# A change to a kernel

A Trainium2 kernel in Tile for eight cores. Each change is traced through the code before it is run; then its result is given, and at the end why.

## The inputs

From the reference program:

~~~python
D_MODEL = 1024
BATCH = 1
SEQ = 1024
DEPTH = 1
GRID_W = 64
CTX_LEN = 256
FF_HALF = 2816
F_GROUPS = 4
F_GROUP_DIM = 128
F_WIDTH = F_GROUPS * F_GROUP_DIM
M_HEADS = 4
M_HEAD_DIM = 256
M_WIDTH = M_HEADS * M_HEAD_DIM
CONV_K = 3
CHUNK = 128
N_ADA = 9
EPS = 1e-6
COL_F = 0
COL_Q = COL_F + F_WIDTH
COL_K = COL_Q + M_WIDTH
COL_V = COL_K + M_WIDTH
COL_O = COL_V + M_WIDTH
COL_GATES = COL_O + M_WIDTH
COL_BR = COL_GATES + 4 * M_HEADS
IN_WIDTH = COL_BR + 2 * D_MODEL
kernel_name = "hybrid_fourier_mlstm_dit_layer"
_drawn_inputs = setup_float32
def setup_float32(seed: int = 0) -> dict:
    key = jax.random.key(0)
    ks = jax.random.split(key, 20)
    nrm = lambda k, shape, s: jax.random.normal(k, shape, jnp.float32) * s
    D = D_MODEL
    b_in = nrm(ks[10], (DEPTH, IN_WIDTH), 0.02)
    f_bias = jnp.linspace(3.0, 6.0, M_HEADS, dtype=jnp.float32)
    b_in = b_in.at[:, COL_GATES + M_HEADS:COL_GATES + 2 * M_HEADS].add(f_bias)
    b_in = b_in.at[:, COL_GATES + 3 * M_HEADS:COL_GATES + 4 * M_HEADS].add(f_bias)
    return {
        "x": nrm(ks[0], (BATCH, SEQ, D), 1.0),
        "c": nrm(ks[1], (BATCH, D), 1.0),
        "ctx": nrm(ks[2], (BATCH, CTX_LEN, D), 1.0),
        "c_ctx": nrm(ks[3], (D,), 1.0),
        "w_ada": nrm(ks[4], (DEPTH, D, N_ADA * D), D ** -0.5),
        "b_ada": nrm(ks[5], (DEPTH, N_ADA * D), 0.02),
        "norm_g": 1.0 + nrm(ks[6], (DEPTH, 6, D), 0.05),
        "w13_a": nrm(ks[7], (DEPTH, D, 2 * FF_HALF), D ** -0.5),
        "w2_a": nrm(ks[8], (DEPTH, FF_HALF, D), FF_HALF ** -0.5),
        "w_in": nrm(ks[9], (DEPTH, D, IN_WIDTH), D ** -0.5),
        "b_in": b_in,
        "conv_w": nrm(ks[11], (DEPTH, CONV_K, 2 * M_WIDTH), CONV_K ** -0.5),
        "conv_b": nrm(ks[12], (DEPTH, 2 * M_WIDTH), 0.02),
        "head_g": 1.0 + nrm(ks[13], (DEPTH, M_WIDTH), 0.05),
        "w_four": nrm(ks[14], (DEPTH, F_WIDTH, D), F_WIDTH ** -0.5),
        "w_mproj": nrm(ks[15], (DEPTH, M_WIDTH, D), M_WIDTH ** -0.5),
        "w_out": nrm(ks[16], (DEPTH, D, D), D ** -0.5),
        "w13_b": nrm(ks[17], (DEPTH, D, 2 * FF_HALF), D ** -0.5),
        "w2_b": nrm(ks[18], (DEPTH, FF_HALF, D), FF_HALF ** -0.5),
    }
def setup_float32(seed=0):
    import zlib
    import numpy as np
    out = dict(_drawn_inputs(seed))
    spreads = {}
    factors = {'ctx': 3.633, 'conv_b': 8.0, 'head_g': 3.81}
    for name, (base, spread) in spreads.items():
        noise = np.random.default_rng([zlib.crc32(name.encode()), seed]).standard_normal(out[name].shape)
        drawn = base * np.exp(spread * noise) if base else spread * noise
        out[name] = __import__('jax').numpy.asarray(drawn.astype(out[name].dtype))
    for name, factor in factors.items():
        out[name] = (out[name] * factor).astype(out[name].dtype)
    return out
def setup_inputs():
    return {k: jnp.asarray(v).astype(jnp.bfloat16) for k, v in setup_float32(0).items()}
~~~

## The kernel

This version passes the check below. Parts that the changes do not touch are left out, as marked.

~~~python
import contextlib
import numpy as np
import ml_dtypes
import concourse.bass as bass
from concourse import mybir
from concourse.libnrt import PhysicalAddress, get_dma_mask_from_physical, logical_to_physical_core_id
from concourse.kernels.custom_comms.operand import DstId, remote_transfer
BF = mybir.dt.bfloat16
F32 = mybir.dt.float32
AF = mybir.ActivationFunctionType
AL = mybir.AluOpType
RG = [list(range(8))]
EPS = 1e-6
def input_shard_spec():
    return {}
def _consts():
# ... lines 17 to 20 left out
    cs = np.stack([np.cos(ang), np.sin(ang)]) / np.sqrt(128.0)
# ... lines 22 to 32 left out
    sel3 = np.zeros((84, 20), np.float32)
# ... lines 34 to 39 left out
def _swap(tc, src, dst):
    with tc.collective(replica_groups=RG, shared_outs=[dst], sems=2) as cc:
        pas = cc.remote_sem_update_broadcast(cc.sems[1]).ins
        for arm in tc.SwitchCoreId([mybir.EngineType.Pool], n=512):
            pd = _phys(arm, (arm.logical % 8) ^ 1)
            free = get_dma_mask_from_physical(arm.pa.phys, pd)
            pa = PhysicalAddress.from_phys(pd)
# ... lines 47 to 51 left out
def kernel(tc, ins, outs):
    nc = tc.nc
    V, S, PE, G, SY = nc.vector, nc.scalar, nc.tensor, nc.gpsimd, nc.sync
    pid = nc.partition_id(engines=[mybir.EngineType.SP, mybir.EngineType.Activation, mybir.EngineType.Pool])
    head = pid // 2
    half = pid % 2
    other = head * 2 + 1 - half
    c_identb, c_cs, c_tm, c_f32, c_sel3, c_msk = _consts()
    d_msk = nc.inline_tensor(c_msk, name="c_msk")
    d_identb = nc.inline_tensor(c_identb, name="c_identb")
    d_cs = nc.inline_tensor(c_cs, name="c_cs")
    d_tm = nc.inline_tensor(c_tm, name="c_tm")
    d_sel3 = nc.inline_tensor(c_sel3, name="c_sel3")
    d_f32 = nc.inline_tensor(c_f32, name="c_f32")
    x, ctx, w_in, b_in = ins["x"], ins["ctx"], ins["w_in"], ins["b_in"]
    out = outs[0]
    ds = bass.ds
    with (
        tc.sbuf_pool(name="sm", bufs=1) as sm,
        tc.sbuf_pool(name="big", bufs=1) as big,
        tc.psum_pool(name="ps", bufs=8) as pp,
        contextlib.ExitStack() as es_,
    ):
        def st(name, shape, dt=F32):
            return sm.tile(shape, dt, name=name)
        def bt(name, shape, off, dt=BF):
            return big.tile(shape, dt, name=name, offset=off)
        def bank(name="pb", dt=F32):
            return pp.tile([128, 512] if dt == F32 else [128, 1024], dt, name=name, tag="b")
# ... lines 81 to 84 left out
                V.tensor_copy(o, i)
            else:
                S.copy(o, i)
# ... lines 88 to 94 stand in the diff
        wada = bt("wada", [128, 8, 1152], RC + 31104)
        wa = ins["w_ada"][0, :, :].rearrange("(k p) f -> p k f", p=128)
        xo = bt("xo", [128, 1024], RC + 5120)
        xc = bt("xc", [64, 1024], RC + 7168)
        xp = bt("xp", [128, 1024], RC + 9216)
        S.dma_start(out=crow[0:8, :], in_=ins["c"][0, :].rearrange("(k p) -> k p", p=128))
        S.dma_start(out=crow[8:16, :], in_=ins["c_ctx"][:].rearrange("(k p) -> k p", p=128))
        SY.dma_start(out=wada[:, :, 0:256], in_=wa[:, :, ds(pid * 256, 256)])
        S.dma_start(out=identb[:], in_=d_identb[:, :])
        SY.dma_start(out=xo[:], in_=x[0, ds(pid * 128, 128), :])
# ... lines 105 to 111 stand in the diff
        wv = ins["w13_a"][0, :, :].rearrange("(k p) f -> p k f", p=128)
        def load13(t, v, f0, fn):
            for e in range(2):
                SY.dma_start(out=t[:, :, e, f0:f0 + fn], in_=v[:, :, ds(half * 1408 + e * 2816 + f0, fn)])
        scr = st("scr", [1, 64], BF)
        scrf = st("scrf", [1, 2])
        ng = [0]
        def gate(src):
            if src.dtype == F32:
                SY.dma_start(out=scrf[:], in_=src)
            else:
                SY.dma_start(out=scr[:, ng[0]:ng[0] + 2], in_=src)
                ng[0] += 2
# ... lines 125 to 130 stand in the diff
        G.memset(halfr[:], 0.5)
        epsc = st("epsc", [128, 1])
        G.memset(epsc[:], EPS)
        ssx = st("ssx", [128, 3])
        G.memset(ssx[:], 1.0)
        gpad = st("gpad", [128, 60])
        G.memset(gpad[:], 0.0)
        mm = st("mm", [128, 2, 11])
        G.memset(mm[:], 0.0)
        arw = st("arw", [84, 128], BF)
        G.memset(arw[:], 0.0)
        nhalf = st("nhalf", [128, 4])
        G.memset(nhalf[:], -0.5)
# ... lines 144 to 149 stand in the diff
        PE.transpose(pT[:, 0:16], csil[:], identb[0:16, 0:16])
        cT = st("cT", [128, 2, 8], BF)
        V.tensor_copy(flat(cT), pT[:, 0:16])
        madd = st("madd", [128, 9, 2])
# ... lines 154 to 160 stand in the diff
                    PE.matmul(pm[:, 2 * b:2 * b + 2], lhsT=wada[:, k, (b0 + b) * 128:(b0 + b + 1) * 128], rhs=cT[:, :, k], start=(k == 0), stop=(k == 7))
            V.tensor_copy(madd[:, b0:b0 + nb, :].rearrange("p a b -> p (a b)"), pm[:, 0:2 * nb])
# ... lines 163 to 175 stand in the diff
        def scvec(name, nsc, ng):
            t = st(name, [128, 8, 2])
            V.scalar_tensor_tensor(t[:], mods[:, nsc * 8:nsc * 8 + 8, :], 1.0, gcol(ng).unsqueeze(2).to_broadcast([128, 8, 2]), AL.add, AL.mult)
            return t
        def gatecol(name, nmod, ng, mul):
            t = st(name, [128, 8, 2])
            V.scalar_tensor_tensor(t[:], mods[:, nmod * 8:nmod * 8 + 8, :], mul, gcol(ng).unsqueeze(2).to_broadcast([128, 8, 2]), AL.mult, AL.mult)
            return t
        scA = scvec("scA", 1, 0)
        gate(mods[0:1, 0, 0:2])
        for f0, fn in ((256, 384), (640, 384), (1024, 384)):
            load13(w13, wv, f0, fn)
        w2a = bt("w2a", [128, 11, 1024], RA + 45056)
# ... lines 189 to 242 stand in the diff
            p = bank("pxt", BF)
            for kk in range(nk):
                k = k0 + kk
                pg = p[:, kk * 320 + 64:kk * 320 + 320].rearrange("p (g s t) -> p s g t", g=2, s=2)
                for (t, n, o) in ((xn[0], 128, pg[:, 0]), (xn[1], 64, p[:, kk * 320:kk * 320 + 64]), (xn[2], 128, pg[:, 1])):
                    PE.transpose(o, t[:, k * 128:(k + 1) * 128], identb[0:n, 0:n])
            for kk in range(nk):
                k = k0 + kk
                for (a, b, wh) in ((64, 320, 0), (0, 64, 1)):
                    o, i_ = uT[:, k, a:b], p[:, kk * 320 + a:kk * 320 + b]
                    if (k + wh) % 2:
                        V.tensor_scalar(o, i_, scA[:, k, wh:wh + 1], mods[:, k, wh:wh + 1], AL.mult, AL.add)
                    else:
                        S.activation(o, i_, AF.Identity, bias=mods[:, k, wh:wh + 1], scale=scA[:, k, wh:wh + 1])
        hT = bt("hT", [128, 11, 320], RC + 18944)
        CG = [(0, 192), (192, 128)]
        def ffn_a_tile(g, m):
            c0, n = CG[g]
            pa, pb = bank("pa"), bank("pbb")
# ... lines 262 to 267 stand in the diff
        yRs = [bt("yR0", [128, 1024], RC + 29056), bt("yR1", [128, 1024], RC + 71232)]
        ySs = [bt("yS0", [128, 1024], RC + 27008), bt("yS1", [128, 1024], RC + 69184)]
# ... lines 270 to 276 stand in the diff
                for k in range(8):
                    PE.transpose(p[:, k * 32:(k + 1) * 32], xc[0:32, k * 128:(k + 1) * 128], identb[0:32, 0:32])
                V.tensor_copy(flat(xTc), p[:, 0:256])
        def rowvec_dg(name, col, dgoff):
            dg = bt("dg" + name, [128, 8, 128], dgoff)
            G.tensor_tensor(dg[:], identb[:].unsqueeze(1).to_broadcast([128, 8, 128]), col[:, :, 0:1].to_broadcast([128, 8, 128]), AL.mult)
            return dg
        def rowvec(name, dg, off):
            r = bt(name, [128, 1024], off)
            for j in range(2):
                p = bank("prv")
                PE.matmul(p[:], lhsT=ones[:], rhs=dg[:, 4 * j:4 * j + 4, :].rearrange("p a b -> p (a b)"), start=True, stop=True)
                copy(r[:, j * 512:(j + 1) * 512], p[:])
            return r
# ... lines 291 to 301 left out
        HS = [slice(0, 512), slice(512, 1024)]
        ownp = [[None, None], [None, None]]
        def mm2a(g, j):
            p = bank("py")
            ownp[g][j] = p
            c0 = 64 + 128 * g
            for m in range(10):
                PE.matmul(p[:], lhsT=hT[:, m, c0:c0 + 128], rhs=w2a[:, m, HS[j]], start=(m == 0), stop=False)
            PE.matmul(p[64:128, :], lhsT=hT[:, 10, c0 + 64:c0 + 128], rhs=w2a[:, 10, HS[j]], start=False, stop=True)
            PE.matmul(p[0:64, :], lhsT=hT[:, 10, c0:c0 + 64], rhs=w2a[:, 10, HS[j]], start=False, stop=False)
            copy(ySs[g][64:128, HS[j]], p[64:128, :])
        def mm2a_send(g):
            _swap(tc, ySs[g][64:128, :], yRs[g][0:64, :])
        def mm2a_add(g):
            for j in range(2):
                PE.matmul(ownp[g][j][0:64, :], lhsT=identb[:, 0:64], rhs=yRs[g][:, HS[j]], start=False, stop=True)
# ... lines 318 to 329 stand in the diff
            V.tensor_tensor(yc0[:], yc0[:], yRc[:], AL.add)
            S.activation(sqc[:], yc0[:], AF.Square)
            V.tensor_tensor(yc0[:], yc0[:], colA[:, :, 1:2].to_broadcast([128, 8, 32]), AL.mult)
            V.tensor_tensor(yc0[:], yc0[:], rstd_cols(sqc, 32, 1.0 / 1024), AL.mult)
            V.tensor_tensor(yc0[:], yc0[:], xTc[:], AL.add)
            S.activation(sqc[:], yc0[:], AF.Square)
        def ctx_chain_b():
            V.tensor_tensor(yc0[:], yc0[:], rstd_cols(sqc, 32, 1.0 / 1024), AL.mult)
# ... lines 338 to 346 stand in the diff
            jk = bt("jk" + name, [n, 1024], joff)
# ... lines 348 to 370 stand in the diff
                for kk in range(4):
                    k = 4 * j + kk
                    s_, b_ = sc[:, k, 0:1], mods[:, shi * 8 + k, 0:1]
                    if kk % 2:
# ... lines 375 to 393 stand in the diff
            p = bank("pog")
            for k in range(8):
                PE.matmul(p[0:64, 0:16], lhsT=u2g[g][:, k, :], rhs=wg[:, k, :], start=(k == 0), stop=(k == 7))
            V.tensor_copy(gsnd[g][:], p[0:64, 0:16])
        uLs = [bt(f"uL{g}", [128, 8, 8, 64], RC + 31104 + 8192 * g) for g in range(2)]
        uC = bt("uC", [128, 8, 8, 32], RC + 47488)
        def gather_c():
            with tc.collective(replica_groups=RG, shared_outs=[uC[:]], sems=1) as cc:
                inc = cc.remote_dma_broadcast_einops(uC[:].rearrange("p r k f -> p r (k f)"), flat(u2C), remote_sem=cc.sems[0], repeat="R p f -> S p R f")
                cc.wait_inc(cc.sems[0], inc, acquire=[uC[:]])
        def gather_u(g):
            gd = gall[64 * g:64 * g + 64, :, :]
            with tc.collective(replica_groups=RG, shared_outs=[uLs[g][:], gd], sems=1) as cc:
                i1 = cc.remote_dma_broadcast_einops(gd, gsnd[g][:], remote_sem=cc.sems[0], repeat="R p f -> S p R f")
# ... lines 408 to 437 stand in the diff
        V.tensor_copy(hpc[:], pT3[:, 0:28])
        bg = st("bg", [128, 16])
        V.tensor_scalar(bg[:], hpc[:, 11:27], 0.5, None, AL.mult)
        wg4 = st("wg4", [128, 8, 4], BF)
        G.tensor_copy(wg4[:], wg[:].rearrange("p k (g h) -> p k g h", h=4)[:, :, :, ds(head, 1)].rearrange("p k g o -> p k (g o)"))
        gb4 = st("gb4", [1, 4], BF)
        G.tensor_copy(gb4[:], gbr[:].rearrange("p (g h) -> p g h", h=4)[:, :, ds(head, 1)].rearrange("p g o -> p (g o)"))
        dgc = bt("dgc", [128, 6, 128], RC + 62912)
        G.tensor_tensor(dgc[:], identb[:].unsqueeze(1).to_broadcast([128, 6, 128]), hpc[:, 0:6].unsqueeze(2).to_broadcast([128, 6, 128]), AL.mult)
        pvb = bank("pvb")
# ... lines 448 to 465 stand in the diff
        wo = bt("wo", [128, 8, 1024], RA + 24576)
        Tm = bt("Tm", [128, 8, 1024], RA + 40960)
        tmv = d_tm[ds(half, 1), :, :].rearrange("o (k p) f -> p (o k) f", p=128)
        late = [(Tm, tmv, k) for k in range(0, 8, 2)]
        for (t, nm, n) in ((wf, "w_four", 4), (wm, "w_mproj", 8), (wo, "w_out", 8)):
            late += [(t, ins[nm][0, :, :].rearrange("(k p) f -> p k f", p=128), k) for k in range(0, n, 2)]
        def load_late(n, src):
            for _ in range(n):
                t, v, k = late.pop(0)
                SY.dma_start(out=t[:, k:k + 2, :], in_=v[:, k:k + 2, :])
        sgo = bt("sgo", [128, 1024], RC + 67136)
        sgT = bt("sgT", [128, 16, 128], RC + 69184)
        def proj_o():
            for j in range(2):
# ... lines 480 to 482 left out
                PE.matmul(p[:], lhsT=ones[0:1, :], rhs=brow[0:1, j * 512:(j + 1) * 512], start=False, stop=True)
                S.activation(sgo[:, j * 512:(j + 1) * 512], p[:], AF.Tanh, scale=0.5)
                p = bank("phg")
                PE.matmul(p[:], lhsT=halfr[32:33, :], rhs=brow[32:33, j * 512:(j + 1) * 512], start=True, stop=True)
                V.scalar_tensor_tensor(sgo[:, j * 512:(j + 1) * 512], sgo[:, j * 512:(j + 1) * 512], 1.0, p[:], AL.add, AL.mult)
        def proj_g(j4):
            p = bank("pgg")
            for i in range(4):
                for k in range(8):
                    PE.matmul(p[:, i * 128:(i + 1) * 128], lhsT=wog[:, k, 1024 + (j4 * 4 + i) * 128:1024 + (j4 * 4 + i + 1) * 128], rhs=u2L[:, k, :], start=(k == 0), stop=(k == 7))
# ... lines 493 to 503 stand in the diff
                V.tensor_tensor(gt[:, :, d, lo:lo + n], sv, gb[:, 2 * d:2 * d + 2].unsqueeze(2).to_broadcast([128, 2, n]), AL.add)
        def ctx_gates():
            p = bank("pcg")
            for n in range(2):
                for k in range(8):
                    PE.matmul(p[:, n * 4:n * 4 + 4], lhsT=uCn[:, k, n * 128:(n + 1) * 128], rhs=wg4[:, k, :], start=(k == 0), stop=(k == 7))
            gcx = st("gcx", [128, 2, 4])
            V.tensor_copy(flat(gcx), p[:, 0:8])
            gates_in(gcx, 0, 2)
        def vtok(n0, nn):
            p = bank("pvt", BF)
            for i in range(nn):
                PE.transpose(p[:, i * 128:(i + 1) * 128], vT[:, (n0 + i) * 128:(n0 + i + 1) * 128], identb[:])
            copy(vx[:, n0:n0 + nn, 0:128], p[:, 0:nn * 128].rearrange("p (a b) -> p a b", b=128))
        kp = bt("kp", [128, 1026], RC + 9216)
        qp = bt("qp", [128, 1026], RC + 11296)
        kpC = bt("kpC", [128, 258], RC + 13376)
        for tl in (kpC, qp, kp):
            w = tl.shape[1]
            G.memset(tl[:, 0:1], 0.0)
            G.memset(tl[:, w - 1:w], 0.0)
        kO = bt("kO", [128, 1280], RC + 13920)
        qO = bt("qO", [128, 1024], RC + 16480)
        kR = bt("kR", [128, 1280], RC + 18528)
        qR = bt("qR", [128, 1024], RC + 21088)
        def project(c0, g, o, bias, eng):
            p = bank("pj")
            n = 512 if g >= 0 else 256
            for k in range(8):
                PE.matmul(p[:, 0:n], lhsT=wp[:, k, c0:c0 + 128], rhs=uLs[g][:, :, k, :] if g >= 0 else uCn[:, k, :], start=(k == 0), stop=(k == 7))
            i_ = p[:, 0:n]
            if g >= 0:
                i_ = i_.rearrange("p (r t) -> p r t", t=64)
                o = o.rearrange("p (r g t) -> p g r t", g=2, t=64)[:, g]
            if eng == 0:
                V.tensor_scalar(o, i_, bias, None, AL.add)
            else:
                S.activation(o, i_, AF.Identity, bias=bias)
        def conv(qi, src, s0, n, dst):
            p = bank("pcv")
            for tap in range(3):
                PE.matmul(p[:, 0:n], lhsT=dgc[:, qi * 3 + tap, :], rhs=src[:, s0 + tap:s0 + tap + n], start=(tap == 0), stop=(tap == 2))
            S.activation(dst, p[:, 0:n], AF.Silu, bias=hpc[:, 6 + qi:7 + qi])
        zT = bt("zT", [128, 1024], RC + 51584)
        zt = bt("zt", [128, 8, 128], RC + 53632)
        def proj_zt(j):
            p = bank("pz2")
            for i in range(4):
                PE.matmul(p[:, i * 128:(i + 1) * 128], lhsT=zT[:, (4 * j + i) * 128:(4 * j + i + 1) * 128], rhs=cs[:], start=True, stop=True)
            copy(zt[:, 4 * j:4 * j + 4, :].rearrange("p a b -> p (a b)"), p[:])
        KB, QB, VB, ZB = hpc[:, 9:10], hpc[:, 8:9], hpc[:, 27:28], hpc[:, 10:11]
        def proj_lat(g):
            project(128, g, kp[:, 1:1025], KB, 1)
            project(0, g, qp[:, 1:1025], QB, 0)
        def proj_lat2(g):
            project(256, g, vT[:, 256:1280], VB, 1)
# ... lines 560 to 575 stand in the diff
        G.tensor_copy(gsel[:], gall[:].rearrange("p r (c h) -> p r c h", h=4)[:, :, :, ds(head, 1)].rearrange("p r c o -> p r (c o)"))
        gates_in(gsel, 2, 8)
# ... lines 578 to 586 stand in the diff
            PE.matmul(pbl[:, d * 10:(d + 1) * 10], lhsT=cf32[:, 2 + d, :], rhs=lf[:, d, :], start=True, stop=True)
        PE.matmul(pbl[:, 20:40], lhsT=onesf[:], rhs=flat(lf), start=True, stop=True)
# ... lines 589 to 592 left out
        for d in range(2):
            V.tensor_tensor(gcols[d], gt[:, 0, d, :], bc[:, d * 10:(d + 1) * 10], AL.subtract)
        for j in range(2):
            conv(1, kp, j * 512, 512, kO[:, 256 + j * 512:768 + j * 512])
        _swap(tc, kO[:], kR[:])
        gate(kR[0:1, 0:2])
        load_late(2, None)
        prw = bank("prw")
        PE.matmul(prw[0:20, 0:128], lhsT=gpad[:, 0:20], rhs=identf, start=True, stop=False)
# ... lines 602 to 731 left out
        for i in range(10):
# ... lines 733 to 750 left out
            for d, pc in enumerate(pcs):
# ... lines 752 to 754 left out
            for d, po in enumerate(pos):
                c_ = order[d][i] - 2
                dn = sm.tile([128, 1], F32, name="dn", tag="dn", bufs=4)
                V.scalar_tensor_tensor(dn[:], po[:, 128:129], -1.0, enm[:, d, i:i + 1], AL.mult, AL.max)
                V.tensor_tensor(dn[:], dn[:], po[:, 128:129], AL.max)
                V.reciprocal(dn[:], dn[:])
                if c_ not in seen:
                    seen.add(c_)
                    S.mul(hf[:, c_, :], po[:, 0:128], dn[:, 0:1])
                else:
# ... lines 765 to 771 stand in the diff
            cc.wait_inc(cc.sems[0], inc, acquire=[rh[:]])
        w13b = bt("w13b", [128, 8, 2, 1408], RB)
        wbv = ins["w13_b"][0, :, :].rearrange("(k p) f -> p k f", p=128)
        for (f0, fn) in ((0, 256), (256, 384), (640, 384), (1024, 384)):
            if f0 == 0:
                gate(rh[0:1, 0, 0:2])
            load13(w13b, wbv, f0, fn)
        def stat(name, lhs, kk, rhs):
            ps = []
            for j in range(2):
# ... lines 782 to 786 left out
                ps.append(p)
            return ps
        yT = bt("yT", [128, 8, 128], RC + 18016)
        y2 = bt("y2", [128, 8, 128], RC + 20064)
        for j, p in enumerate(stat("pA", wf, 4, rys)):
            V.scalar_tensor_tensor(yT[:, 4 * j:4 * j + 4, :].rearrange("p a b -> p (a b)"), sgT[:, 4 * j:4 * j + 4, :].rearrange("p a b -> p (a b)"), 1.0, p[:], AL.add, AL.mult)
        ssh = st("ssh", [128, 4])
        rsh = st("rsh", [128, 4])
# ... lines 795 to 797 left out
        for h in range(4):
            hs = slice(h * 256, (h + 1) * 256)
            if h < 2:
# ... lines 801 to 808 stand in the diff
            V.tensor_scalar(hm[:, hs], hm[:, hs], rsh[:, h:h + 1], None, AL.mult)
        hmT = bt("hmT", [128, 8, 128], RC + 15968)
        p = bank("ptr", BF)
        for k in range(8):
            PE.transpose(p[:, k * 128:(k + 1) * 128], hm[:, k * 128:(k + 1) * 128], identb[:])
        V.tensor_copy(hmT[:, 0:4, :].rearrange("p a b -> p (a b)"), p[:, 0:512])
        S.copy(hmT[:, 4:8, :].rearrange("p a b -> p (a b)"), p[:, 512:1024])
        for j, p in enumerate(stat("pB", wm, 8, hmT)):
            sl_ = slice(4 * j, 4 * j + 4)
            V.scalar_tensor_tensor(y2[:, sl_, :].rearrange("p a b -> p (a b)"), sgT[:, 8 + 4 * j:12 + 4 * j, :].rearrange("p a b -> p (a b)"), 1.0, p[:], AL.add, AL.mult)
            V.tensor_tensor(yT[:, sl_, :], yT[:, sl_, :], y2[:, sl_, :], AL.add)
        rvM = rowvec("rvM", rowvec_dg("rvM", colM, RC + 55680), RC + 22112)
# ... lines 821 to 836 left out
        hB = bt("hB", [128, 11, 2, 2, 64], RC + 35200)
# ... lines 838 to 873 left out
        def finish(g):
# ... lines 875 to 877 left out
            og = bt(f"og{g}", [64, 8, 1024], (RA + 8192, RB)[g])
            res = (h2, h2b)[g]
            residual(bown[g], rvB, [res[0:64, a] for a in HS], [ob[:, a] for a in HS], f"F{g}", RC + 53632, RC + 51584, 1.0 / 1024, 64)
# ... lines 881 to 883 left out
            SY.dma_start(out=ov[g * 64:(g + 1) * 64], in_=og[:])
        for m in range(NE, 11):
            mm1b_g(0, m)
        rvB = rowvec("rvB", dgB, RC + 46976)
# ... lines 888 to 890 left out
        for m in range(NE, 8):
            mm1b_g(1, m)
# ... lines 893 to 898 stand in the diff
~~~

## The check

Each version is built for the chip and then run in the instruction-level simulator with its race detector on. The run must end, and the outputs must be finite and agree with the reference within bounds. A version can fail by a data race, a semaphore race, a deadlock, NaN or inf, wrong values, a read of memory that it has not written, or a refusal by the build. The simulator fills memory that was never written with NaN and refuses most reads of bytes that still belong to an earlier tile. Tile gives a tile its slot at its first write; tiles of one tag take their slots in the order in which the code first writes them, while other ready work may be reordered; a deadlock over slots is found when the kernel is built.

## Change 1, to the kernel above

~~~diff
--- before.py
+++ after.py
@@ -88,7 +88,7 @@
         def flat(t):
             return t[:].rearrange("p a b -> p (a b)")
         RA, RB, RC = 0, 67584, 67584 + 57472
-        es_.enter_context(tc.manual_schedule(engines={mybir.EngineType.PE, mybir.EngineType.Pool, mybir.EngineType.SP}))
+        es_.enter_context(tc.manual_schedule(engines={mybir.EngineType.PE, mybir.EngineType.Pool, mybir.EngineType.SP, mybir.EngineType.DVE, mybir.EngineType.Activation}))
         identb = st("identb", [128, 128], BF)
         crow = st("crow", [16, 128], BF)
         prow = st("prow", [120, 128], BF)
@@ -105,7 +105,6 @@
         SY.dma_start(out=xc[0:32, :], in_=ctx[0, ds(pid * 32, 32), :])
         SY.dma_start(out=xc[32:64, :], in_=ctx[0, ds(other * 32, 32), :])
         SY.dma_start(out=xp[:], in_=x[0, ds(other * 128, 128), :])
-        xr1 = bt("xr1", [64, 1024], RC + 11776)
         SY.dma_start(out=prow[0:72, :], in_=ins["b_ada"][0, :].rearrange("(k p) -> k p", p=128))
         SY.dma_start(out=prow[72:120, :], in_=ins["norm_g"][0, :, :].rearrange("n (k p) -> (n k) p", p=128))
         w13 = bt("w13", [128, 8, 2, 1408], RA)
@@ -125,6 +124,8 @@
         load13(w13, wv, 0, 256)
         ones = st("ones", [128, 128], BF)
         G.memset(ones[:], 1.0)
+        warmr = bt("warmr", [128, 512], RC + 27008)
+        G.memset(warmr[:], 0.0)
         onesf = st("onesf", [128, 128])
         G.memset(onesf[:], 1.0)
         halfr = st("halfr", [128, 128], BF)
@@ -144,6 +145,10 @@
         dummy = st("dummy", [128, 1])
         def preload(func, after):
             S.activation(dummy[0:1, :], after, func, bias=epsc[0:1, :], scale=0.0)
+        def warm(n):
+            p = bank("pwarm")
+            for _ in range(n):
+                PE.matmul(p[:], lhsT=ones[:], rhs=warmr[:], start=True, stop=True)
         csil = st("csil", [16, 128], BF)
         S.activation(csil[:], crow[:], AF.Silu)
         pT = bank("pT", BF)
@@ -154,7 +159,7 @@
         mall = st("mall", [128, 72, 2])
         mods = st("mods", [128, 72, 2])
         pcol = st("pcol", [128, 120])
-        def ada(b0, nb, lo, tot):
+        def ada(b0, nb, lo, tot, mid=None):
             pm = bank("pm")
             for b in range(nb):
                 for k in range(8):
@@ -163,13 +168,29 @@
             dst = mall[:, lo:lo + tot, :].rearrange("p (r b) j -> p r (b j)", r=8)
             with tc.collective(replica_groups=RG, shared_outs=[dst], sems=1) as cc:
                 inc = cc.remote_dma_broadcast_einops(dst, madd[:, b0:b0 + nb, :].rearrange("p a b -> p (a b)"), remote_sem=cc.sems[0], repeat="R p f -> S p R f")
+                if mid:
+                    mid()
                 cc.wait_inc(cc.sems[0], inc, acquire=[dst])
         def ada_bias(lo, tot):
             V.tensor_tensor(mods[:, lo:lo + tot, :], mall[:, lo:lo + tot, :], pcol[:, lo:lo + tot].unsqueeze(2).to_broadcast([128, tot, 2]), AL.add)
-        ada(0, 2, 0, 16)
+        rsx = st("rsx", [128, 3])
+        xn = [bt(f"xn{i}", [n, 1024], RC + 56704 + 2048 * i) for i, n in enumerate((128, 64, 128))]
+        def x_stats():
+            for i, (t, n) in enumerate(((xo, 128), (xc, 64), (xp, 128))):
+                if i != 1:
+                    S.activation(xn[i][:], t[:], AF.Square, accum_out=ssx[0:n, i:i + 1])
+                else:
+                    V.scalar_tensor_tensor(xn[i][:], t[:], 1.0, t[:], AL.mult, AL.mult, accum_out=ssx[0:n, i:i + 1])
+            for (a, b) in ((0, 2), (2, 3)):
+                G.tensor_scalar(rsx[:, a:b], ssx[:, a:b], 1.0 / 1024, EPS, AL.mult, AL.add)
+                G.tensor_tensor(rsx[:, a:b], rsx[:, a:b], nhalf[:, 0:b - a], AL.pow)
+            warm(6)
+        ada(0, 2, 0, 16, x_stats)
         pT2 = bank("pT2", BF)
         PE.transpose(pT2[:, 0:120], prow[:], identb[0:120, 0:120])
         V.tensor_copy(pcol[:], pT2[:, 0:120])
+        for i, (t, n) in enumerate(((xo, 128), (xc, 64), (xp, 128))):
+            V.tensor_scalar(xn[i][:], t[:], rsx[0:n, i:i + 1], None, AL.mult)
         ada_bias(0, 16)
         def gcol(n):
             return pcol[:, 72 + n * 8:80 + n * 8]
@@ -189,54 +210,15 @@
         w2v = ins["w2_a"][0, :, :]
         SY.dma_start(out=w2a[:, 0:6, :], in_=w2v[ds(half * 1408, 768), :].rearrange("(k p) f -> p k f", p=128))
         SY.dma_start(out=w2a[:, 6:11, :], in_=w2v[ds(half * 1408 + 768, 640), :].rearrange("(k p) f -> p k f", p=128))
-        SY.dma_start(out=xr1[:], in_=x[0, ds(pid * 128 + 64, 64), :])
-        for a in (256, 704):
-            SY.dma_start(out=wada[:, :, a:a + 448], in_=wa[:, :, ds(pid * 896 + 2048 + a - 256, 448)])
-        wp = bt("wp", [128, 8, 512], RB)
-        wiv = w_in[0, :, :].rearrange("(k p) f -> p k f", p=128)
-        wg = st("wg", [128, 8, 16], BF)
-        SY.dma_start(out=wg[:], in_=wiv[:, :, 4608:4624])
-        hrow = st("hrow", [28, 128], BF)
-        cw = ins["conv_w"][0, :, :]
-        for j, base in enumerate((0, 1024)):
-            SY.dma_start(out=hrow[j * 3:j * 3 + 3, :], in_=cw[:, ds(pid * 128 + base, 128)])
-            SY.dma_start(out=hrow[6 + j:7 + j, :], in_=ins["conv_b"][:, ds(pid * 128 + base, 128)])
-            SY.dma_start(out=hrow[8 + j:9 + j, :], in_=b_in[:, ds(pid * 128 + 512 + base, 128)])
-        SY.dma_start(out=hrow[10:11, :], in_=b_in[:, ds(head * 128, 128)])
-        SY.dma_start(out=hrow[11:27, :], in_=b_in[0, 4624:6672].rearrange("(k p) -> k p", p=128))
-        gbr = st("gbr", [1, 16], BF)
-        SY.dma_start(out=gbr[:], in_=b_in[:, 4608:4624])
-        SY.dma_start(out=hrow[27:28, :], in_=b_in[:, ds(pid * 128 + 2560, 128)])
-        brow = st("brow", [33, 1024], BF)
-        SY.dma_start(out=brow[0:1, :], in_=b_in[:, 3584:4608])
-        SY.dma_start(out=brow[32:33, :], in_=ins["head_g"][:, :])
-        mskb = st("mskb", [128, 2, 128], BF)
-        SY.dma_start(out=mskb[:].rearrange("p a b -> p (a b)"), in_=d_msk[:, :])
         cf32 = st("cf32", [128, 4, 128])
         SY.dma_start(out=cf32[:].rearrange("p a b -> p (a b)"), in_=d_f32[:, :])
         identf, jrev = cf32[:, 0, :], cf32[:, 1, :]
-        sel3 = st("sel3", [84, 20], BF)
-        SY.dma_start(out=sel3[:], in_=d_sel3[:, :])
-        cs = st("cs", [128, 128], BF)
-        SY.dma_start(out=cs[:], in_=d_cs[ds(half, 1), :, :].rearrange("o p f -> p (o f)"))
-        for (o_, base) in ((256, 2560), (128, 1536), (0, 512)):
-            SY.dma_start(out=wp[:, :, o_:o_ + 128], in_=wiv[:, :, ds(pid * 128 + base, 128)])
-        SY.dma_start(out=wp[:, :, 384:512], in_=wiv[:, :, ds(head * 128, 128)])
+        wiv = w_in[0, :, :].rearrange("(k p) f -> p k f", p=128)
+        for a in (256, 704):
+            SY.dma_start(out=wada[:, :, a:a + 448], in_=wa[:, :, ds(pid * 896 + 2048 + a - 256, 448)])
         wog = bt("wog", [128, 8, 3072], RB + 8320)
         def load_og(a):
             SY.dma_start(out=wog[:, :, a:a + 256], in_=wiv[:, :, (3584 + a if a < 1024 else 3600 + a):(3840 + a if a < 1024 else 3856 + a)])
-        rsx = st("rsx", [128, 3])
-        xn = [bt(f"xn{i}", [n, 1024], RC + 56704 + 2048 * i) for i, n in enumerate((128, 64, 128))]
-        for i, (t, n) in enumerate(((xo, 128), (xc, 64), (xp, 128))):
-            if i != 1:
-                S.activation(xn[i][:], t[:], AF.Square, accum_out=ssx[0:n, i:i + 1])
-            else:
-                V.scalar_tensor_tensor(xn[i][:], t[:], 1.0, t[:], AL.mult, AL.mult, accum_out=ssx[0:n, i:i + 1])
-        for (a, b) in ((0, 2), (2, 3)):
-            G.tensor_scalar(rsx[:, a:b], ssx[:, a:b], 1.0 / 1024, EPS, AL.mult, AL.add)
-            G.tensor_tensor(rsx[:, a:b], rsx[:, a:b], nhalf[:, 0:b - a], AL.pow)
-        for i, (t, n) in enumerate(((xo, 128), (xc, 64), (xp, 128))):
-            V.tensor_scalar(xn[i][:], t[:], rsx[0:n, i:i + 1], None, AL.mult)
         uT = bt("uT", [128, 8, 320], RC + 13824)
         for k0 in (0, 3, 6):
             nk = min(3, 8 - k0)
@@ -262,6 +244,9 @@
             for e, p in ((0, pa), (1, pb)):
                 for k in range(8):
                     PE.matmul(p[:, 0:n], lhsT=w13[:, k, e, m * 128:(m + 1) * 128], rhs=uT[:, k, c0:c0 + n], start=(k == 0), stop=(k == 7))
+            return lambda: ffn_a_ev(g, m, pa, pb)
+        def ffn_a_ev(g, m, pa, pb):
+            c0, n = CG[g]
             sl = bt("sl", [128, 320], RC + 49536 + 640 * (m % 2))
             S.activation(sl[:, 0:n], pa[:, 0:n], AF.Silu)
             V.tensor_tensor(hT[:, m, c0:c0 + n], sl[:, 0:n], pb[:, 0:n], AL.mult)
@@ -270,7 +255,7 @@
         for g in range(2):
             G.memset(yRs[g][64:128, :], 0.0)
         for m in range(11):
-            ffn_a_tile(0, m)
+            ffn_a_tile(0, m)()
             if m == 7:
                 xTc = bt("xTc", [128, 8, 32], RC + 11264)
                 p = bank("pxr", BF)
@@ -318,12 +303,15 @@
         def rstd_cols(sq, T, scale):
             p = bank("prs")
             for k in range(8):
-                PE.matmul(p[:, 0:T], lhsT=ones[:], rhs=sq[:, k, :], start=(k == 0), stop=(k == 7))
-            r0 = sm.tile([128, 32], F32, name="rs0", tag="rs0")
-            S.activation(r0[:], p[:, 0:T], AF.Sqrt, bias=epsc[:], scale=scale)
-            r1 = sm.tile([128, 32], F32, name="rs1", tag="rs1")
-            V.reciprocal(r1[:], r0[:])
-            return r1[:].unsqueeze(1).to_broadcast([128, 8, T])
+                PE.matmul(p[0:T, 0:1], lhsT=sq[:, k, :], rhs=ones[:, 0:1], start=(k == 0), stop=(k == 7))
+            r0 = sm.tile([32, 1], F32, name="rs0", tag="rs0")
+            V.tensor_scalar(r0[:], p[0:T, 0:1], scale, EPS, AL.mult, AL.add)
+            G.tensor_tensor(r0[:], r0[:], nhalf[0:T, 0:1], AL.pow)
+            dr = sm.tile([32, 32], F32, name="dr", tag="dr")
+            V.tensor_scalar(dr[:], identf[0:T, 0:T], r0[:, 0:1], None, AL.mult)
+            p = bank("prt")
+            PE.matmul(p[:, 0:T], lhsT=onesf[0:T, :], rhs=dr[:], start=True, stop=True)
+            return p[:, 0:T].unsqueeze(1).to_broadcast([128, 8, T])
         u2C = bt("u2C", [128, 8, 32], RC + 4608)
         sqc = bt("sqc", [128, 8, 32], RC + 65536)
         def ctx_chain_a():
@@ -338,9 +326,9 @@
             V.tensor_tensor(yc0[:], yc0[:], scM[:, :, 1:2].to_broadcast([128, 8, 32]), AL.mult)
             V.tensor_tensor(u2C[:], yc0[:], mods[:, 24:32, 1:2].to_broadcast([128, 8, 32]), AL.add)
         def rsq(o, i, scale):
-            S.activation(o, i, AF.Sqrt, bias=epsc[0:o.shape[0], :], scale=scale)
-            V.reciprocal(o, o)
-        def residual(ps, rv, resid, h, name, yoff, joff, scale, n=128):
+            G.tensor_scalar(o, i, scale, EPS, AL.mult, AL.add)
+            G.tensor_tensor(o, o, nhalf[0:o.shape[0], 0:o.shape[1]], AL.pow)
+        def residual_g(ps, rv, resid, h, name, yoff, joff, scale, n=128):
             ss = st("ss" + name, [n, 2])
             r = st("r" + name, [n, 1])
             yv = bt("yv" + name, [n, 1024], yoff)
@@ -348,23 +336,27 @@
             for j in range(2):
                 S.activation(jk[:, HS[j]], ps[j][0:n, :], AF.Square, accum_out=ss[:, j:j + 1])
                 V.tensor_tensor(yv[:, HS[j]], ps[j][0:n, :], rv[0:n, HS[j]], AL.mult)
-            V.tensor_tensor(r[:], ss[:, 0:1], ss[:, 1:2], AL.add)
+            G.tensor_tensor(r[:], ss[:, 0:1], ss[:, 1:2], AL.add)
             rsq(r[:], r[:], scale)
-            for j in range(2):
-                V.tensor_scalar(yv[:, HS[j]], yv[:, HS[j]], r[:, 0:1], None, AL.mult)
-                V.tensor_tensor(h[j], yv[:, HS[j]], resid[j], AL.add)
-        def norm_t(h, sc, shi, u, name, xoff, joff, n=128):
+            yield
+            for j in range(2):
+                V.scalar_tensor_tensor(h[j], yv[:, HS[j]], r[:, 0:1], resid[j], AL.mult, AL.add)
+                yield
+        def norm_t_g(h, sc, shi, u, name, xoff, joff, n=128):
             ss = st("st" + name, [n, 2])
             r = st("rt" + name, [n, 1])
             xn_ = bt("xn" + name, [n, 1024], xoff)
             jk = bt("jt" + name, [n, 1024], joff)
             for j in range(2):
                 S.activation(jk[:, HS[j]], h[:, HS[j]], AF.Square, accum_out=ss[:, j:j + 1])
-            V.tensor_tensor(r[:], ss[:, 0:1], ss[:, 1:2], AL.add)
+            G.tensor_tensor(r[:], ss[:, 0:1], ss[:, 1:2], AL.add)
             rsq(r[:], r[:], 1.0 / 1024)
+            yield
             p = [bank("pnt", BF), bank("pnt", BF)]
             for j in range(2):
                 V.tensor_scalar(xn_[:, HS[j]], h[:, HS[j]], r[:, 0:1], None, AL.mult)
+            yield
+            for j in range(2):
                 for k in range(4):
                     PE.transpose(p[j][:, k * n:(k + 1) * n], xn_[:, (4 * j + k) * 128:(4 * j + k + 1) * 128], identb[0:n, 0:n])
             for j in range(2):
@@ -375,19 +367,39 @@
                         V.tensor_scalar(u[:, k, :], p[j][:, kk * n:(kk + 1) * n], s_, b_, AL.mult, AL.add)
                     else:
                         S.activation(u[:, k, :], p[j][:, kk * n:(kk + 1) * n], AF.Identity, bias=b_, scale=s_)
+            yield
+        def residual(*a):
+            for _ in residual_g(*a):
+                pass
+        def norm_t(*a):
+            for _ in norm_t_g(*a):
+                pass
+        def interleave(work, chain):
+            ev = None
+            for w in work:
+                e = w()
+                next(chain, None)
+                if ev:
+                    ev()
+                ev = e
+            if ev:
+                ev()
+            for _ in chain:
+                pass
         h1 = bt("h1", [128, 1024], RC)
         u2L = bt("u2L", [128, 8, 128], RC + 2560)
         u2g = [bt(f"u2g{g}", [128, 8, 64], RC + 66048 + 1024 * g) for g in range(2)]
         hls = [None, None]
-        def chain_res(g):
+        def chain_g(g):
             hl_ = bt(f"h1l{g}", [64, 1024], RC + 60800)
-            hls[g] = hl_
             res = (xo, xr1)[g]
-            residual(ownp[g], rvA, [res[0:64, a] for a in HS], [hl_[:, a] for a in HS], f"A{g}", RC + 51584, RC + 53632, 1.0 / 1024, 64)
-            (V, G)[g].tensor_copy(h1[64 * g:64 * g + 64, :], hl_[:])
-        def chain_norm(g):
-            norm_t(hls[g], scM, 3, u2g[g], f"A{g}", RC + 56704, RC + 53632, 64)
+            yield from residual_g(ownp[g], rvA, [res[0:64, a] for a in HS], [hl_[:, a] for a in HS], f"A{g}", RC + 51584, RC + 53632, 1.0 / 1024, 64)
+            yield from norm_t_g(hl_, scM, 3, u2g[g], f"A{g}", RC + 56704, RC + 53632, 64)
+            own_gates(g)
+            gather_u(g)
             G.tensor_copy(u2L[:, :, 64 * g:64 * g + 64], u2g[g][:])
+            V.tensor_copy(h1[64 * g:64 * g + 64, :], hl_[:])
+            yield
         gsnd = [st(f"gsnd{g}", [64, 16]) for g in range(2)]
         gall = st("gall", [128, 8, 16])
         def own_gates(g):
@@ -408,30 +420,64 @@
                 i2 = cc.remote_dma_broadcast_einops(uLs[g][:].rearrange("p r k f -> p r (k f)"), flat(u2g[g]), remote_sem=cc.sems[0], repeat="R p f -> S p R f")
                 cc.wait_inc(cc.sems[0], i1 + i2, acquire=[uLs[g][:], gd])
         mm2a(0, 0)
+        ada(2, 7, 16, 56)
         mm2a(0, 1)
         mm2a_send(0)
-        gate(hT[0:1, 10, 0:2])
-        for a in range(0, 1024, 256):
+        ada_bias(16, 56)
+        gate(mods[0:1, 16, 0:2])
+        wp = bt("wp", [128, 8, 512], RB)
+        wg = st("wg", [128, 8, 16], BF)
+        SY.dma_start(out=wg[:], in_=wiv[:, :, 4608:4624])
+        hrow = st("hrow", [28, 128], BF)
+        cw = ins["conv_w"][0, :, :]
+        for j, base in enumerate((0, 1024)):
+            SY.dma_start(out=hrow[j * 3:j * 3 + 3, :], in_=cw[:, ds(pid * 128 + base, 128)])
+            SY.dma_start(out=hrow[6 + j:7 + j, :], in_=ins["conv_b"][:, ds(pid * 128 + base, 128)])
+            SY.dma_start(out=hrow[8 + j:9 + j, :], in_=b_in[:, ds(pid * 128 + 512 + base, 128)])
+        SY.dma_start(out=hrow[10:11, :], in_=b_in[:, ds(head * 128, 128)])
+        SY.dma_start(out=hrow[11:27, :], in_=b_in[0, 4624:6672].rearrange("(k p) -> k p", p=128))
+        gbr = st("gbr", [1, 16], BF)
+        SY.dma_start(out=gbr[:], in_=b_in[:, 4608:4624])
+        SY.dma_start(out=hrow[27:28, :], in_=b_in[:, ds(pid * 128 + 2560, 128)])
+        brow = st("brow", [33, 1024], BF)
+        SY.dma_start(out=brow[0:1, :], in_=b_in[:, 3584:4608])
+        SY.dma_start(out=brow[32:33, :], in_=ins["head_g"][:, :])
+        mskb = st("mskb", [128, 2, 128], BF)
+        SY.dma_start(out=mskb[:].rearrange("p a b -> p (a b)"), in_=d_msk[:, :])
+        sel3 = st("sel3", [84, 20], BF)
+        SY.dma_start(out=sel3[:], in_=d_sel3[:, :])
+        cs = st("cs", [128, 128], BF)
+        SY.dma_start(out=cs[:], in_=d_cs[ds(half, 1), :, :].rearrange("o p f -> p (o f)"))
+        for (o_, base) in ((256, 2560), (128, 1536), (0, 512)):
+            SY.dma_start(out=wp[:, :, o_:o_ + 128], in_=wiv[:, :, ds(pid * 128 + base, 128)])
+        SY.dma_start(out=wp[:, :, 384:512], in_=wiv[:, :, ds(head * 128, 128)])
+        xr1 = bt("xr1", [64, 1024], RC + 7168)
+        SY.dma_start(out=xr1[:], in_=x[0, ds(pid * 128 + 64, 64), :])
+        for a in (0, 256):
             load_og(a)
-        for m in range(3):
-            ffn_a_tile(1, m)
-        ada(2, 7, 16, 56)
-        ada_bias(16, 56)
         colA = gatecol("colA", 2, 1, 0.5)
         scM = scvec("scM", 4, 2)
+        dgA = bt("dgrvA", [128, 8, 128], RC + 60800)
+        for k in range(8):
+            V.tensor_scalar(dgA[:, k, :], identb[:], colA[:, k, 0:1], None, AL.mult)
         colM = gatecol("colM", 5, 3, 0.5)
         scB = scvec("scB", 7, 4)
         colB = gatecol("colB", 8, 5, 0.5)
-        dgA = rowvec_dg("rvA", colA, RC + 60800)
-        for m in range(3, 6):
-            ffn_a_tile(1, m)
+        t0, t1 = ffn_a_tile(1, 0), ffn_a_tile(1, 1)
+        rvA = rowvec("rvA", dgA, RC + 58752)
+        t0()
+        t2 = ffn_a_tile(1, 2)
+        t1()
         mm2a_add(0)
-        for m in range(6, 8):
-            ffn_a_tile(1, m)
-        rvA = rowvec("rvA", dgA, RC + 58752)
-        for m in range(8, 11):
-            ffn_a_tile(1, m)
-        preload(AF.Sqrt, hT[0:1, 10, 200:201])
+        ch = chain_g(0)
+        next(ch)
+        t3 = ffn_a_tile(1, 3)
+        t2()
+        t3()
+        interleave([lambda m=m: ffn_a_tile(1, m) for m in range(4, 11)], ch)
+        gate(uLs[0][0:1, 0, 0, 0:2])
+        for a in (512, 768):
+            load_og(a)
         hpc = st("hpc", [128, 28])
         pT3 = bank("pT3", BF)
         PE.transpose(pT3[:, 0:28], hrow[:], identb[0:28, 0:28])
@@ -448,18 +494,14 @@
         PE.matmul(pvb[:, 0:4], lhsT=ones[0:1, :], rhs=gb4[:], start=True, stop=True)
         gb = st("gb", [128, 4])
         V.tensor_copy(gb[:], pvb[:, 0:4])
-        chain_res(0)
+        mm2a(1, 0)
         ctx_chain_a()
-        mm2a(1, 0)
-        chain_norm(0)
-        own_gates(0)
-        ctx_chain_b()
-        gather_u(0)
-        gather_c()
         mm2a(1, 1)
         mm2a_send(1)
+        ctx_chain_b()
+        gather_c()
         gate(yRs[1][0:1, 0:2])
-        for a in range(1024, 3072, 256):
+        for a in range(1024, 2048, 256):
             load_og(a)
         wf = bt("wf", [128, 4, 1024], RA)
         wm = bt("wm", [128, 8, 1024], RA + 8192)
@@ -493,11 +535,12 @@
             for i in range(4):
                 S.activation(sgT[:, j4 * 4 + i, :], p[:, i * 128:(i + 1) * 128], AF.Tanh, bias=bg[:, j4 * 4 + i:j4 * 4 + i + 1], scale=0.5)
         uCn = bt("uCn", [128, 8, 256], RC + 13824)
-        V.tensor_copy(uCn[:].rearrange("p k (r q) -> p k r q", q=32), uC[:].rearrange("p r k q -> p k r q"))
+        def uCn_copy():
+            V.tensor_copy(uCn[:].rearrange("p k (r q) -> p k r q", q=32), uC[:].rearrange("p r k q -> p k r q"))
         vx = bt("vx", [128, 10, 129], RC + 28256)
         G.memset(vx[:, :, 128:129], 1.0)
         gt = st("gt", [128, 2, 2, 10])
-        vT = bt("vT", [128, 1280], RC + 5120)
+        vT = bt("vT", [128, 1280], RC + 23136)
         def gates_in(src, lo, n):
             for d in range(2):
                 sv = src[:, :, 2 * d:2 * d + 2].rearrange("p n e -> p e n") if d == 0 else src[:, ::-1, 2:4].rearrange("p n e -> p e n")
@@ -560,16 +603,24 @@
             project(384, g, zT[:], ZB, 0)
         proj_lat(0)
         mm2a_add(1)
-        ctx_gates()
-        project(128, -1, kpC[:, 1:257], KB, 0)
-        project(256, -1, vT[:, 0:256], VB, 0)
-        chain_res(1)
-        conv(1, kpC, 0, 256, kO[:, 0:256])
-        proj_lat2(0)
-        chain_norm(1)
-        own_gates(1)
-        gather_u(1)
+        ch = chain_g(1)
+        next(ch)
+        def c_gates():
+            uCn_copy()
+            ctx_gates()
+        def c_conv():
+            conv(1, kpC, 0, 256, kO[:, 0:256])
+        interleave([
+            lambda: project(256, 0, vT[:, 256:1280], VB, 1),
+            lambda: project(384, 0, zT[:], ZB, 0),
+            c_gates,
+            lambda: project(128, -1, kpC[:, 1:257], KB, 0),
+            lambda: project(256, -1, vT[:, 0:256], VB, 0),
+            c_conv,
+        ], ch)
         gate(uLs[1][0:1, 0, 0, 0:2])
+        for a in range(2048, 3072, 256):
+            load_og(a)
         load_late(4, None)
         proj_o()
         gsel = st("gsel", [128, 8, 4])
@@ -578,9 +629,10 @@
         lf = st("lf", [128, 2, 10])
         sp = st("sp", [128, 2, 10])
         S.activation(sp[:], gt[:, 1, :, :], AF.Abs)
-        S.activation(sp[:], sp[:], AF.Exp, scale=-1.0)
-        S.activation(sp[:], sp[:], AF.Ln, bias=1.0)
-        V.scalar_tensor_tensor(lf[:], gt[:, 1, :, :], 0.0, sp[:], AL.min, AL.subtract)
+        S.activation(sp[:], sp[:], AF.Tanh, scale=0.5)
+        V.tensor_scalar(sp[:], sp[:], 0.5, 0.5, AL.mult, AL.add)
+        S.activation(sp[:], sp[:], AF.Ln)
+        V.scalar_tensor_tensor(lf[:], gt[:, 1, :, :], 0.0, sp[:], AL.min, AL.add)
         proj_lat(1)
         pbl = bank("pbl")
         for d in range(2):
@@ -765,7 +817,6 @@
                     V.scalar_tensor_tensor(hl[:, c_, :], po[:, 0:128], dn[:, 0:1], hf[:, c_, :], AL.mult, AL.add)
         proj_g(2)
         proj_g(3)
-        preload(AF.Sqrt, sgT[0:1, 15, 0:1])
         rh = bt("rh", [128, 8, 128], RC + 51584)
         with tc.collective(replica_groups=RG, shared_outs=[rh[:]], sems=1) as cc:
             inc = cc.remote_dma_broadcast_einops(rh[:], hl[:], remote_sem=cc.sems[0], rearrange="R p S f -> S p R f")
@@ -801,8 +852,7 @@
                 S.activation(hj[:, hs], rhv[:, hs], AF.Square, accum_out=ssh[:, h:h + 1])
             else:
                 V.scalar_tensor_tensor(hj[:, hs], rhv[:, hs], 1.0, rhv[:, hs], AL.mult, AL.mult, accum_out=ssh[:, h:h + 1])
-        S.activation(rsh[:], ssh[:], AF.Sqrt, bias=epsc[:], scale=1.0 / 256)
-        V.reciprocal(rsh[:], rsh[:])
+        rsq(rsh[:], ssh[:], 1.0 / 256)
         V.tensor_tensor(hm[:], rhv, sgo[:], AL.mult)
         for h in range(4):
             hs = slice(h * 256, (h + 1) * 256)
@@ -893,6 +943,5 @@
         finish(0)
         for m in range(8, 11):
             mm1b_g(1, m)
-        preload(AF.Sqrt, hB[0:1, 10, 1, 0, 0:1])
         mm2b(1)
         finish(1)
~~~

### Trace

1. Hunks in order.
- The manual schedule gains DVE and Activation, so all five engines keep program order.
- `xr1` moves from RC+11776 to RC+7168 and is loaded later. `warmr` (1024 B) is added at RC+27008.
- `warm` adds a bank of tag "b". `ada` takes `mid`. `x_stats` moves inside the first `ada`.
- Loads of `wp`, `wg`, `hrow` and others move behind `ada(2, 7, 16, 56)`. `wog` loads are spread out.
- `ffn_a_tile` returns its evacuation as a closure.
- `rstd_cols` becomes a [T,1] column, a Pool pow, a diagonal and a matmul, returning PSUM. `rsq` moves to Pool.
- `residual` and `norm_t` become generators. `interleave` and `chain_g` are new.
- `uCn_copy` is deferred. `vT` moves from RC+5120 to RC+23136.
- The g=1 chain is interleaved with six projection items. Softplus is rewritten with Tanh and Ln. Sqrt preloads are removed.

2. Does `warmr` collide? It covers RC+27008..28032, inside `ySs[0]` (27008..29056). It is read by `warm(6)` inside the first `ada`. `copy(ySs[g][64:128, HS[j]], p[64:128, :])` comes after that, so the order is right.

3. Is `xr1` safe at RC+7168..9216? Those are the bytes of `xc`. The last read of `xc` is `PE.transpose(p[:, k * 32:(k + 1) * 32], xc[0:32, ...` at m == 7 of the first FFN loop. The `xr1` DMA is issued much later, after `gate(mods[0:1, 16, 0:2])`. Closed.

4. Operands of the new `rstd_cols`. `V.tensor_scalar(r0[:], p[0:T, 0:1], ...)` has one PSUM input. The Pool pow works on `r0` in SBUF. The returned PSUM bank is the only PSUM input of `V.tensor_tensor(yc0[:], yc0[:], rstd_cols(...))`. The Trainium skill's PSUM page allows VectorE one PSUM tensor input and Pool none, and both hold. `identf` is written by the `cf32` load, earlier in the code.

5. Banks around the first chain.
- `ownp[0]` holds two, t0 two, t1 two, and `rvA` uses two. That is 8, with `pm` already released by its copy into `madd`.
- t2 then takes the banks that the `rvA` copies and t0 free. `mm2a_add(0)` and the first `next(ch)` release `ownp[0]`.
- In `interleave`, the current tile, the previous tile, two `pnt` banks and `pog` make at most 7. No bank cycle here.

6. The first `interleave` run by hand, m = 4..10 with seven items. After `next(ch)` the steps are h[0], h[1], norm statistics, scaling, transposes, gates and gather, then end. `yvA0` is at RC+51584..53632 and `jkA0` at RC+53632..55680. The `sl` tiles are at RC+49536..50816. No work item writes 51584..55680, so the first chain closes.

7. The second `interleave`, same question: does a work item write bytes that the chain holds? The items are `project(256, 0, vT...)`, `project(384, 0, zT[:], ZB, 0)`, `c_gates`, the two context projections and `c_conv`.
- `zT = bt("zT", [128, 1024], RC + 51584)` covers RC+51584..53632.
- `chain_g(1)` calls `residual_g(..., f"A{g}", RC + 51584, ...)`, and `yv = bt("yv" + name, [n, 1024], yoff)` makes `yvA1` at RC+51584..53632. These are the same bytes.

8. Order of `yvA1` and `zT` on VectorE.
- First `next(ch)`: `V.tensor_tensor(yv[:, HS[j]], ps[j][0:n, :], rv[0:n, HS[j]], AL.mult)` for j = 0, 1. `yvA1` now owns the bytes.
- Item 0: `vT` through ScalarE. Then `next(chain)` emits h[0], which reads `yv[:, 0:512]`.
- Item 1: `project(384, 0, zT[:], ZB, 0)` has eng == 0, so `V.tensor_scalar(o, i_, bias, None, AL.add)` makes the first write of `zT`. `project` evacuates at once and returns None, so nothing is delayed.
- After it, `next(chain)` emits h[1]: `V.scalar_tensor_tensor(h[j], yv[:, HS[j]], r[:, 0:1], resid[j], AL.mult, AL.add)` with j = 1, the last read of `yvA1`.

9. Can VectorE escape this? The `zT` write needs `yvA1` released. The release needs h[1]. Both are VectorE instructions, and h[1] stands behind the `zT` write. The first hunk adds `mybir.EngineType.DVE` to the manual schedule, so h[1] cannot move ahead. In the version before, `chain_res(1)` was emitted whole before `proj_lat2(0)`, so the last read of `yvA1` preceded the `zT` write. The new order is a cycle on one queue.

10. Is a second cycle present in `c_gates`?
- `kpC` is [128, 258] bf16 at RC+13376, 516 B, ending at RC+13892. `uCn` starts at RC+13824. They share 68 bytes.
- Before, `uCn` was written first, and the `kpC` memset on Pool could wait until `project(256, -1, ...)` had read `uCn`. VectorE was not held to program order then.
- Now `uCn_copy` comes after `G.memset(tl[:, 0:1], 0.0)` on `kpC`. Pool also runs that memset before the `r` arithmetic of `chain_g(1)`, which h[0] on VectorE needs, so `kpC` surely owns its bytes first.
- The `uCn` write then needs `kpC` released. Its last read is `conv(1, kpC, 0, 256, ...)`, behind `project(128, -1, kpC[:, 1:257], KB, 0)`, which reads `uCn`. This is a second cycle.

11. `vT` at RC+23136..25696 starts where `qR` ends (21088 + 2048 = 23136) and lies in `hT` (18944..25984). `mm2a(1, 1)`, the last reader of `hT`, precedes the `vT` writes. Tiles in lines 602 to 731 are not visible, and nothing is rested on them.

12. Softplus: with a = |f|, `sp` becomes 0.5·tanh(a/2) + 0.5 = sigmoid(a). Its Ln is −log(1 + e^(−a)), now added to min(f, 0) instead of subtracted with the opposite sign. The value is the same.

13. Weighing. The cycle of step 9 is met first in VectorE's order, and that of step 10 follows behind it. Both hold on every schedule, since the fixed queue orders leave no alternative. Overlapping offset tiles are ordered by release, so the expected form is a slot deadlock found when the kernel is built. If the overlap were not waited for, h[1] would read bytes taken over by `zT`, a less likely form. The forecast is a deadlock.

Verdict before the run: it deadlocks (chance of passing: 4 in 100).

### Result

The version deadlocked.

~~~text
concourse.bass_interp.DeadlockException: Deadlock detected!
Tile zT_2745 (needed by I-2801, InstTensorScalarPtr from kernel.py::582) is waiting for a slot of tag 'offset=176640 bytes=2048 bufs=1 align_bytes=32' of pool 'big' (bufs=1); all of that tag's slots are held by yvA1_2772.
If the tiles on a line above must be live at the same time, raise bufs= for their tag or give some of them another tag.
If tiles on the same bytes must be live at the same time, give one of them other bytes, for example with offset= or a larger ring window.
Core 0, ins I-2802, InstTensorScalarPtr from kernel.py::343 deadlocked waiting for instruction I-2801, InstTensorScalarPtr from kernel.py::582 to start in instruction I-2802
Core 0, ins I-2803, InstTensorCopy from kernel.py::539 deadlocked waiting for instruction I-2802, InstTensorScalarPtr from kernel.py::343 to start in instruction I-2803
Core 0, ins I-2805, InstMatmult from kernel.py::552 deadlocked waiting for instruction I-2803, InstTensorCopy from kernel.py::539 to complete in instruction I-2805
Core 0, ins I-2806, InstMatmult from kernel.py::552 deadlocked waiting for instruction I-2803, InstTensorCopy from kernel.py::539 to complete in instruction I-2806
Core 0, ins I-2806, InstMatmult from kernel.py::552 deadlocked waiting for instruction I-2805, InstMatmult from kernel.py::552 to start in instruction I-2806
Core 0, ins I-2807, InstMatmult from kernel.py::552 deadlocked waiting for instruction I-2806, InstMatmult from kernel.py::552 to start in instruction I-2807
Core 0, ins I-2809, InstMatmult from kernel.py::552 deadlocked waiting for in
~~~

## Trying a fix

Steps 7 to 9 found it: `zT_2745`, needed by I-2801, waits for `yvA1_2772` at offset 176640, whose reader I-2802 stands behind it. Swapping two items puts h[1] first. Step 10's cycle of `uCn` and `kpC` is also mended, by moving `kpC` to bytes that `xo` has left.

~~~diff
--- before.py
+++ after.py
@@ -561,5 +561,5 @@
         kp = bt("kp", [128, 1026], RC + 9216)
         qp = bt("qp", [128, 1026], RC + 11296)
-        kpC = bt("kpC", [128, 258], RC + 13376)
+        kpC = bt("kpC", [128, 258], RC + 5120)
         for tl in (kpC, qp, kp):
             w = tl.shape[1]
@@ -613,6 +613,6 @@
         interleave([
             lambda: project(256, 0, vT[:, 256:1280], VB, 1),
+            c_gates,
             lambda: project(384, 0, zT[:], ZB, 0),
-            c_gates,
             lambda: project(128, -1, kpC[:, 1:257], KB, 0),
             lambda: project(256, -1, vT[:, 0:256], VB, 0),
~~~

After `c_gates` the chain emits h[1], the last read of `yvA1`, so the later `zT` write finds its bytes free. `kpC` at RC+5120..5636 lies clear of `uCn` and of `xr1`, and the last printed read of `xo` is in the first chain. The interleaving stays. Risks are a left-out tile that meets the new place of `vT` or `kpC`, and a later fault that the deadlock hid; the printed lines show neither. Chance of passing: 77 in 100.

The patched version passed the check.

The run confirms that the two hunks together let the build order every instruction; the patched version was not run on a chip. The patch cures the fault: the last read of `yvA1` now precedes the first write of `zT`. Neither hunk was run alone, so the need for the `kpC` move is not proven. It gives up the early place of the `zT` projection. Other bytes for `zT` would have kept the item order.

## Why change 1 failed

Tiles placed by offset on overlapping bytes keep their first writes in program order, and each waits for the last use of the tiles written earlier there. The message states the wait for the held slot. On a queue with a fixed order, that last use must therefore not stand behind the write that waits for it. Before the change `chain_res(1)` was issued whole before `proj_lat2(0)`, and VectorE was not held to program order.

On a chip. The build stops while the instructions are being ordered, so no program exists and nothing reaches a chip.

The trace in hindsight. The forecast was right. Steps 7 to 9 decided it, and they hold.

Step 10's second cycle does not appear in the printed part of the message, which is cut off, and no run shows it alone; the patched version moves `kpC` to RC+5120, off `uCn`, and does not have it. The doubt in step 13, whether the overlap would be waited for or read over, is settled: it is waited for. Step 11 left lines 602 to 731 open and rested nothing on them; the patched version passed with `vT` at RC+23136.

To carry over. When a change splits a chain into interleaved pieces and fixes an engine's program order, check each work item's first write of an offset tile against the earlier tiles on the same bytes whose last use is still to come. The order deadlocks if that use cannot run until the write has, whether it stands behind the write on the same queue or waits for it through other engines.
